# A change to a kernel

A Trainium2 kernel in raw Bass. Each change is traced through the code before it is run; then its result is given, and at the end why.

## The inputs

From the reference program:

~~~python
D_MODEL = 1024
BATCH = 1
SEQ = 512
DEPTH = 1
CHUNK = 64
Q_BLOCK = 128
FOX_HEADS = 8
FOX_HEAD_DIM = 64
FOX_WIDTH = FOX_HEADS * FOX_HEAD_DIM
GLA_HEADS = 4
GLA_KEY_DIM = 128
GLA_VAL_DIM = 256
GLA_QK_WIDTH = GLA_HEADS * GLA_KEY_DIM
GLA_V_WIDTH = GLA_HEADS * GLA_VAL_DIM
GLA_GATE_RANK = 16
GLA_GATE_TEMP = 16.0
GLA_NORM_EPS = 1e-5
PEER_HEADS = 8
PEER_N_KEYS = 128
PEER_N_EXPERTS = PEER_N_KEYS * PEER_N_KEYS
PEER_QUERY_DIM = 256
PEER_HALF = PEER_QUERY_DIM // 2
PEER_TOPK = 16
PEER_TOKEN_BLOCK = 128
ALPHA = (2.0 * DEPTH) ** 0.25
BETA = (8.0 * DEPTH) ** -0.25
LN_EPS = 1e-5
IN_SPLIT_SIZES = (FOX_WIDTH, FOX_WIDTH, FOX_WIDTH, FOX_HEADS,
                  GLA_QK_WIDTH, GLA_QK_WIDTH, GLA_V_WIDTH, GLA_V_WIDTH, GLA_GATE_RANK,
                  D_MODEL, D_MODEL)
IN_WIDTH = sum(IN_SPLIT_SIZES)
IN_SPLIT_POINTS = tuple(int(v) for v in np.cumsum(IN_SPLIT_SIZES)[:-1])
kernel_name = "hybrid_fox_gla_peer_block"
_drawn_inputs = setup_inputs
def setup_inputs(seed: int = 0) -> dict:
    key = jax.random.key(seed)
    ks = jax.random.split(key, 17)
    f32 = jnp.float32
    nrm = lambda k, shape: jax.random.normal(k, shape, f32)
    L = DEPTH
    return {
        "x": nrm(ks[0], (BATCH, SEQ, D_MODEL)),
        "w_in": nrm(ks[1], (L, D_MODEL, IN_WIDTH)) * D_MODEL ** -0.5,
        "fox_f_bias": 3.0 + 0.5 * nrm(ks[2], (L, FOX_HEADS)),
        "gla_gate_up": nrm(ks[3], (L, GLA_GATE_RANK, GLA_QK_WIDTH)) * GLA_GATE_RANK ** -0.5,
        "gla_gate_bias": 0.1 * nrm(ks[4], (L, GLA_QK_WIDTH)),
        "gla_norm_gain": 1.0 + 0.02 * nrm(ks[5], (L, GLA_HEADS, GLA_VAL_DIM)),
        "w_out_fox": nrm(ks[6], (L, FOX_WIDTH, D_MODEL)) * FOX_WIDTH ** -0.5,
        "w_out_gla": nrm(ks[7], (L, GLA_V_WIDTH, D_MODEL)) * GLA_V_WIDTH ** -0.5,
        "w_out": nrm(ks[8], (L, D_MODEL, D_MODEL)) * (D_MODEL ** -0.5 * BETA),
        "ln1_gain": 1.0 + 0.02 * nrm(ks[9], (L, D_MODEL)),
        "ln1_bias": 0.02 * nrm(ks[10], (L, D_MODEL)),
        "peer_w_query": nrm(ks[11], (L, D_MODEL, PEER_HEADS, PEER_QUERY_DIM)) * D_MODEL ** -0.5,
        "peer_sub_keys": nrm(ks[12], (L, PEER_HEADS, 2, PEER_N_KEYS, PEER_HALF)) * PEER_HALF ** -0.5,
        "peer_expert_u": nrm(ks[13], (L, PEER_N_EXPERTS, D_MODEL)) * D_MODEL ** -0.5,
        "peer_expert_v": nrm(ks[14], (L, PEER_N_EXPERTS, D_MODEL)) * BETA,
        "ln2_gain": 1.0 + 0.02 * nrm(ks[15], (L, D_MODEL)),
        "ln2_bias": 0.02 * nrm(ks[16], (L, D_MODEL)),
    }
def setup_inputs(seed=0):
    import zlib
    import numpy as np
    out = dict(_drawn_inputs(seed))
    spreads = {}
    factors = {'gla_norm_gain': 3.729, 'ln2_gain': 2.862, 'ln2_bias': 2.858}
    for name, (base, spread) in spreads.items():
        noise = np.random.default_rng([zlib.crc32(name.encode()), seed]).standard_normal(out[name].shape)
        drawn = base * np.exp(spread * noise) if base else spread * noise
        out[name] = __import__('jax').numpy.asarray(drawn.astype(out[name].dtype))
    for name, factor in factors.items():
        out[name] = (out[name] * factor).astype(out[name].dtype)
    return out
~~~

## The kernel

This version passes the check below. Parts that the changes do not touch are left out, as marked.

~~~python
from contextlib import ExitStack
import concourse.bass as bass
from concourse import mybir
ALU = mybir.AluOpType
ACT = mybir.ActivationFunctionType
AX = mybir.AxisListType
F32 = mybir.dt.float32
F32R = mybir.dt.float32r
BF16 = mybir.dt.bfloat16
U32 = mybir.dt.uint32
P = 128
D = 1024
S = 512
KC = D // P
# ... lines 15 to 23 left out
NKEY = 128
TOPK = 16
HP = 2 * PH
# ... lines 27 to 30 left out
QW = 1024
RING = 8
STAGE = 4
# ... lines 34 to 38 left out
DENSE = TB - 1
# ... lines 40 to 54 left out
CHUNK_PICKS = 8
FIRST_PICK = 6
LAST_PICK = 122
LN_FIRST = 123
TAIL_TILES = 5
# ... lines 60 to 69 stand in the diff
          ln1_gain, ln1_bias, ln2_gain, ln2_bias, keysT, expert_uT, expert_v, out):
    gate_dram = nc.dram_tensor("gate_scratch", [NKEY, P, ND], F32, kind="Internal").ap()
    act_dram = nc.dram_tensor("activation_scratch", [NKEY, P, S], F32, kind="Internal").ap()
    with ExitStack() as ctx:
        origin = (nc.sbuf_base + 127) // 128 * 128
        ctx.enter_context(nc.sbuf_tensor("arena", [P, (411 * KIB // 2 + 128) // 4], F32))
        def at(name, shape, dt, kib):
            return nc.alloc_sbuf_tensor_at(name, shape, dt, offset=origin + int(kib * KIB))
        stage = at("stage", [P, STAGE, QW], F32, 0)
        w_hi = at("w_hi", [P, RING, QW], F32R, 16)
        w_lo = at("w_lo", [P, RING, QW], F32R, 48)
        x_hi = at("x_hi", [P, KC, S], F32R, 80)
        x_lo = at("x_lo", [P, KC, S], F32R, 96)
        Q = 112
# ... lines 84 to 120 left out
        top_i = at("top_i", [P, TB, HP, TOPK], U32, Q + 40)
        keys = at("keys", [P, HP, NKEY], F32, Q + 52)
        score = at("score", [P, SC_SLOTS, TB, NKEY], F32, Q + 60)
        pairs = at("pairs", [P, PH, NCAND], F32, Q + 68)
        cand = at("cand", [P, PH, TOPK * TOPK], F32, Q + 68)
# ... lines 126 to 131 stand in the diff
        wt_lo = at("wt_lo", [P, WT, ND], F32R, Q + 69)
        ln_g2 = at("ln_g2", [P, D], F32, 80)
        ln_b2 = at("ln_b2", [P, D], F32, 84)
        E = Q + 80
        ident = at("ident", [P, P], F32, E)
# ... lines 137 to 139 left out
        iota_n = at("iota_n", [P, NKEY], F32, E + 1.5)
# ... lines 141 to 162 left out
        act_out = [at("act_out_a", [P, S], F32, Q + 56), at("act_out_b", [P, S], F32, Q + 58)]
# ... lines 164 to 179 left out
        bank = [ctx.enter_context(nc.psum_tensor(f"bank{i}", [P, 512], F32)) for i in range(8)]
# ... lines 181 to 183 left out
        def sem(name):
            return ctx.enter_context(nc.semaphore(name))
        landed = [sem(f"landed{i}") for i in range(STAGE)]
        hi_done, split_done, quarter_used = sem("hi_done"), sem("split_done"), sem("quarter_used")
        const_made, pool_step = sem("const_made"), sem("pool_step")
        xt_in = [sem(f"xt_in{i}") for i in range(5)]
        small_in, gate_up_in, bias_in, gla_gain_in, gain_in = sem("small_in"), sem("gate_up_in"), sem("bias_in"), sem("gla_gain_in"), sem("gain_in")
        xt_hi, xt_split = sem("xt_hi"), sem("xt_split")
        sel_made, sel_ready = sem("sel_made"), sem("sel_ready")
        small_done, glr_ready, ff_ready, cum_ready = sem("small_done"), sem("glr_ready"), sem("ff_ready"), sem("cum_ready")
        aux_done, proj_evac = sem("aux_done"), sem("proj_evac")
        la_ready, kdec_ready = sem("la_ready"), sem("kdec_ready")
        warm_made = sem("warm_made")
        ind_made, tot_turned, etot_ready = sem("ind_made"), sem("tot_turned"), sem("etot_ready")
        z_parts, later_ready, la_hi_done, la_split = sem("z_parts"), sem("later_ready"), sem("la_hi_done"), sem("la_split")
        fill_done, fill_evac = sem("fill_done"), sem("fill_evac")
        fox_logits, fox_max, fox_exp, fox_norm = sem("fox_logits"), sem("fox_max"), sem("fox_exp"), sem("fox_norm")
        fox_turned, fox_pT, fox_pv, fox_hi, fox_split = sem("fox_turned"), sem("fox_pT"), sem("fox_pv"), sem("fox_hi"), sem("fox_split")
        kv_done, state_done, o_read, o_evac = sem("kv_done"), sem("state_done"), sem("o_read"), sem("o_evac")
        rms_sqrt, silu_ready, o_gated = sem("rms_sqrt"), sem("silu_ready"), sem("o_gated")
        wout_done = sem("wout_done")
        oT_done, oT_hi, oT_split = sem("oT_done"), sem("oT_hi"), sem("oT_split")
        sig_ready, merged, m_hi_done, m_split = sem("sig_ready"), sem("merged"), sem("m_hi_done"), sem("m_split")
        x_in, ln_var, ln_sqrt, x1_ready, acc_ready = sem("x_in"), sem("ln_var"), sem("ln_sqrt"), sem("x1_ready"), sem("acc_ready")
        x1T_done, x1T_hi, x1T_split = sem("x1T_done"), sem("x1T_hi"), sem("x1T_split")
        q_evac, keys_in = sem("q_evac"), sem("keys_in")
        q_part, q_tokens, q_turned = sem("q_part"), sem("q_tokens"), sem("q_turned")
        sc_done, sc_evac, first_done = sem("sc_done"), sem("sc_evac"), sem("first_done")
        best_ready, gate_exp, eidx_ready = sem("best_ready"), sem("gate_exp"), sem("eidx_ready")
        zeros_made, zero_filled, scat_ready = sem("zeros_made"), sem("zero_filled"), sem("scat_ready")
        scattered = [sem(f"scattered{b}") for b in range(DENSE)]
        gathered = [sem(f"gathered{i}") for i in range(GATHER)]
        act_got = [sem(f"act_got{i}") for i in range(NPICK // CHUNK_PICKS)]
        picked, value_split = sem("picked"), sem("value_split")
        act_written = [sem("act_written_a"), sem("act_written_b")]
        gates_in = [sem(f"gates_in{i}") for i in range(UNITS_HELD)]
        act_in = [sem(f"act_in{i}") for i in range(UNITS_HELD)]
        gelu_done, wt_mul, wt_hi_done, wt_done = sem("gelu_done"), sem("wt_mul"), sem("wt_hi_done"), sem("wt_done")
# ... lines 222 to 227 stand in the diff
        first_query = first_wout + 8
        first_expert = first_query + HP
        first_value = first_expert + NKEY
        X_PIECES = [0, 1, 2, 4, 6, 8]
        PT_UNITS = ["fq", "fk", "z", "fv", "sfx", "tot"]
# ... lines 233 to 237 left out
        first_fill = 4 * STREAMED.index("gk")
        def fill_quarters_used(halves):
            used = 0
            for h in range(halves):
# ... lines 242 to 244 left out
                elif r == TB - 1:
                    used += 2
            return used
        def wait_fill(eng, p):
            name, r = FILL[p]
            if name == "gq":
                eng.wait_ge(quarter_used, first_fill + 4 + r + 1)
            elif r == TB - 1:
                eng.wait_ge(quarter_used, 4 * STREAMED.index(name) + 4)
            else:
                eng.wait_ge(fill_done, sum(q != "gq" and rr < TB - 1 for q, rr in FILL[:p + 1]))
# ... lines 256 to 261 left out
            return c + 1 if c < Q_LATE else c + 2
        def wait_product(eng, name, r):
            if name in AUX:
                eng.wait_ge(aux_done, 4 * AUX.index(name) + r + 1)
            else:
                by_column = name in ("fq", "fk", "gq")
# ... lines 268 to 277 stand in the diff
            def load(n, src, width=QW):
                if n >= STAGE:
                    wait_split(sp, n - STAGE)
                sp.dma_start(stage[:, n % STAGE, 0:width], src).then_inc(landed[n % STAGE], 16)
            def load_x(j):
                k = slice(X_PIECES[j], X_PIECES[j + 1])
                sp.dma_start(xT_raw[:, k, :], xT[:, k, :]).then_inc(xt_in[j], 16)
            def zero_fill(f):
                if f == 0:
                    sp.wait_ge(zeros_made, 1)
                u = NKEY * ND // P // FILLS
# ... lines 289 to 294 left out
            for n in range(first_expert):
# ... lines 296 to 319 left out
        def _(pool):
            steps = [0]
            def step(ins):
                steps[0] += 1
                ins.then_inc(pool_step, 1)
                pool.wait_ge(pool_step, steps[0])
# ... lines 326 to 348 left out
            def split_low(n, slot, width):
                pool.wait_ge(hi_done, n + 1)
                nc.gpsimd.tensor_tensor(w_lo[:, slot, 0:width], stage[:, slot % STAGE, 0:width],
                                        w_hi[:, slot, 0:width], ALU.subtract).then_inc(split_done, 1)
# ... lines 353 to 360 left out
            for n in range(1, first_expert):
# ... lines 362 to 368 left out
                fox = first_merge <= n < first_wout and (n - first_merge) % 4 == 3
# ... lines 370 to 386 left out
            def scatter_head(b, h):
# ... lines 388 to 391 left out
                for k in range(h * HEAD_PICKS, (h + 1) * HEAD_PICKS):
                    due = tiles_due(cells_sent[0])
                    if cells_sent[0] == 0 or due > tiles_due(cells_sent[0] - 1):
                        pool.wait_ge(quarter_used, first_expert + due)
# ... lines 396 to 408 left out
            pool.wait_ge(quarter_used, first_value)
            for k in range(4):
                gather_row(k)
            for parity in range(2):
                pool.wait_ge(act_written[parity], 16 * NKEY // 2)
# ... lines 414 to 416 left out
            for k in range(4, NPICK):
                gather_row(k)
                while acts_due < min(NPICK, 2 * k, k + 2 * CHUNK_PICKS):
                    gather_act(acts_due)
                    acts_due += 1
# ... lines 422 to 429 stand in the diff
            def columns(dst, a_hi, a_lo, kc=KC):
                n = quarter[0]
                pe.wait_ge(split_done, n + 1)
                s = n % RING
                for k in range(kc):
                    c = slice(k * P, (k + 1) * P)
                    ins = mm3(dst, w_hi[:, s, c], w_lo[:, s, c], a_hi[:, k, :], a_lo[:, k, :], k == 0, k == kc - 1)
                quarter[0] += 1
                return ins.then_inc(quarter_used, 1)
            def rows(dsts, a_hi, a_lo):
                for q in range(4):
                    n = quarter[0]
                    pe.wait_ge(split_done, n + 1)
                    s = n % RING
                    for kk in range(2):
                        k = 2 * q + kk
                        c = slice(kk * 512, kk * 512 + 512)
                        for t in range(TB):
                            r = slice(t * P, (t + 1) * P)
                            ins = mm3(dsts[t][:], a_hi[:, k, r], a_lo[:, k, r], w_hi[:, s, c], w_lo[:, s, c],
                                      k == 0, k == KC - 1)
                    ins.then_inc(quarter_used, 1)
# ... lines 452 to 457 left out
            for k in range(3):
                pe.wait_ge(xt_in[X_PIECES.index(k)], 16)
# ... lines 460 to 465 left out
            ins.then_inc(quarter_used, 1)
            quarter[0] += 1
            for k in range(3, KC):
                if k in X_PIECES:
                    pe.wait_ge(xt_in[X_PIECES.index(k)], 16)
                ins = mm(bank[7][0:SMALL, :], small_sb[:, k, :], xT_raw[:, k, :], start=False, stop=(k == KC - 1))
            ins.then_inc(small_done, 1)
            for u, name in enumerate(PT_UNITS):
# ... lines 474 to 487 left out
                elif name == "sfx":
                    pe.wait_ge(later_ready, 1)
                    for t in range(TB):
                        pe.wait_ge(la_split, t + 1)
                        mm(b[t][:], later_r[:], la_lo[:, t, :], start=True, stop=False)
                        mm(b[t][:], later_r[:], la_hi[:, t, :], start=False, stop=True).then_inc(aux_done, 1)
# ... lines 494 to 503 left out
            pe.wait_ge(proj_evac, 4 * PT_UNITS.index("sfx") + 3)
            def fill(i, quarters=range(4)):
                p, half = divmod(i, 2)
                name, r = FILL[p]
                dst = fill_bank[p]
                opens = half == 0 and quarters[0] == 0
# ... lines 510 to 662 left out
            for t in range(1, TB):
                for half in range(2):
                    for k in range(KC):
# ... lines 666 to 668 left out
                        if t == TB - 1 and k % 2 == 1:
                            ins.then_inc(quarter_used, 1)
# ... lines 671 to 691 left out
            ins.then_inc(quarter_used, Q_LATE)
            quarter[0] += Q_LATE
            pe.wait_ge(keys_in, 16)
            def key_scores(c, blocks):
                ts = range(TB) if blocks is None else range(blocks)
# ... lines 697 to 700 left out
            for c in range(Q_LATE, HP):
# ... lines 702 to 712 left out
                else:
                    if c == Q_LATE + 1:
                        pe.wait_ge(q_evac, Q_LATE + 2)
                        for j in range(Q_LATE):
                            ins = mm(bank[7][:, j * P:(j + 1) * P], qT[:, j, DENSE * P:S], keys[:, j, :], start=True, stop=True)
# ... lines 718 to 724 left out
            def score_tile(tile):
                n = first_expert + tile
                s = n % RING
                wait_split(pe, n)
                if tile >= 2:
                    pe.wait_ge(gelu_done, tile - 1)
# ... lines 731 to 739 stand in the diff
                s, w = n % RING, v % WT
                r, c = slice((b - 1) * P, b * P), slice(half * 512, half * 512 + 512)
                return mm3(bank[2 * b + half][:], wt_hi[:, w, r], wt_lo[:, w, r], w_hi[:, s, c], w_lo[:, s, c],
                           v == 0, v == NKEY - 1)
            for v in range(NKEY - TAIL_TILES):
# ... lines 745 to 749 left out
                ins.then_inc(quarter_used, 1)
            for v in range(NKEY - TAIL_TILES, NKEY):
                wait_split(pe, first_value + v)
            pe.wait_ge(wt_done, NKEY)
            for b in range(1, TB):
                for half in range(2):
                    for v in range(NKEY - TAIL_TILES, NKEY):
# ... lines 757 to 759 left out
        def _(sc):
            act_f = nc.scalar.activation
            steps = [0]
            def step(ins):
                steps[0] += 1
                ins.then_inc(act_step, 1)
                sc.wait_ge(act_step, steps[0])
            next_hi = [0]
            def round_quarter(n, slot, width, land, free):
                sc.wait_ge(landed[slot % STAGE], land)
                if free is not None:
                    sc.wait_ge(quarter_used, free)
                act_f(w_hi[:, slot, 0:width], stage[:, slot % STAGE, 0:width], ACT.Copy).then_inc(hi_done, 1)
# ... lines 773 to 780 stand in the diff
            sc.dma_start(gate_up_sb[GRANK:GRANK + 1, :], gate_bias).then_inc(gate_up_in, 16)
            sc.dma_start(f_bias, fox_f_bias.rearrange("a h -> h a")).then_inc(bias_in, 16)
            for k in range(KC):
                if k == 2:
                    ahead(0)
                if k in X_PIECES:
                    sc.wait_ge(xt_in[X_PIECES.index(k)], 16)
                act_f(x_hi[:, k, :], xT_raw[:, k, :], ACT.Copy).then_inc(xt_hi, 1)
            ahead(3)
            sc.wait_ge(const_made, 1)
            act_f(later_r[:], later[:], ACT.Copy).then_inc(later_ready, 1)
            sc.wait_ge(small_done, 1)
            act_f(glrT[0:GRANK, :], bank[7][32:32 + GRANK, :], ACT.Copy).then_inc(glr_ready, 1)
# ... lines 794 to 798 left out
            for u, name in enumerate(PT_UNITS):
                if name == "z":
                    sc.wait_ge(sel_made, 1)
                    act_f(head_sel[:], head_sel_raw[:], ACT.Copy).then_inc(sel_ready, 1)
                if name == "fv":
                    act_f(tmp[:, 0, 0:1], eps_col, ACT.Exp)
                for r in range(4):
# ... lines 806 to 812 left out
                    if name == "fq":
                        if r == 0:
                            sc.wait_ge(xt_split, KC)
                        act_f(fqT[:, r, :], b[:], ACT.Copy, scale=FD ** -0.5).then_inc(proj_evac, 1)
                    elif name == "fk":
                        act_f(fkT[:, r, :], b[:], ACT.Copy).then_inc(proj_evac, 1)
                    elif name == "fv":
                        act_f(fv[:, r, :], b[:], ACT.Copy).then_inc(proj_evac, 1)
                    elif name == "z" and r % 2 == 1:
# ... lines 822 to 831 left out
                        if r == 3:
                            for t in range(TB):
                                sc.wait_ge(la_ready, t + 1)
                                act_f(la_hi[:, t, :], la[:, t, :], ACT.Copy).then_inc(la_hi_done, 1)
# ... lines 836 to 842 left out
            def evac_fill(p):
                name, r = FILL[p]
                wait_fill(sc, p)
                if name == "gq":
                    act_f(gqT[:, r, :], fill_bank[p][:], ACT.Copy, scale=GK ** -0.5).then_inc(fill_evac, 1)
                elif name == "gg0":
                    act_f(silu_a[:, r, :], fill_bank[p][:], ACT.Silu).then_inc(fill_evac, 1)
                else:
# ... lines 851 to 853 left out
                    act_f(gv[:, r, c:c + 512], fill_bank[p][:], ACT.Copy).then_inc(fill_evac, 1)
            for i in range(NS + 5):
# ... lines 856 to 865 left out
                if i == 3:
                    sc.wait_ge(tot_turned, 1)
                    act_f(tiny[:, 80:80 + GH * NCH], bank[6][:, 0:GH * NCH], ACT.Copy).then_inc(etot_ready, 1)
# ... lines 869 to 910 left out
            for d in range(KC):
# ... lines 912 to 922 left out
                sc.wait_ge(quarter_used, first_merge + 4 * d + 2)
                act_f(sig_b[:, d % 2, :], b[1][:], ACT.Sigmoid).then_inc(sig_ready, 1)
            ahead(first_wout + 5)
            sc.wait_ge(quarter_used, first_wout)
# ... lines 927 to 932 left out
            def round_x1(t):
                for half in range(2):
                    sc.wait_ge(x1T_done, 2 * t + half + 1)
                    act_f(x_hi[:, 4 * half:4 * half + 4, t * P:(t + 1) * P],
                          bank[2 * t + half][:].rearrange("p (k t) -> p k t", k=4), ACT.Copy).then_inc(x1T_hi, 1)
# ... lines 938 to 946 left out
            def evac_scores(e):
                sc.wait_ge(sc_done, e)
                if e <= Q_LATE:
                    act_f(score[:, e - 1, 0:DENSE, :], score_bank[e - 1][:, 0:ND].rearrange("p (t n) -> p t n", t=DENSE),
                          ACT.Copy).then_inc(sc_evac, 1)
                elif e == Q_LATE + 1:
                    act_f(score[:, :, DENSE, :], bank[7][:].rearrange("p (c n) -> p c n", c=Q_LATE),
                          ACT.Copy).then_inc(sc_evac, 1)
                else:
                    c = e - 2
                    sc.wait_ge(first_done, max(score_event(c - SC_SLOTS), Q_LATE + 1))
                    act_f(score[:, c % SC_SLOTS, :, :], score_bank[c][:].rearrange("p (t n) -> p t n", t=TB),
                          ACT.Copy).then_inc(sc_evac, 1)
            for c in range(Q_LATE):
                sc.wait_ge(q_part, c + 1)
                act_f(qT[:, c, 0:ND], bank[c][:, 0:ND], ACT.Copy).then_inc(q_evac, 1)
# ... lines 963 to 965 left out
            sc.wait_ge(quarter_used, first_query + Q_LATE)
            act_f(tmp[:, 0, 0:Q_LATE * P], bank[7][:, 0:Q_LATE * P], ACT.Copy).then_inc(q_tokens, 1)
            for c in range(Q_LATE, HP):
                ahead(first_query + c + 5)
                if c == Q_LATE + 1:
                    sc.wait_ge(q_turned, 1)
                    act_f(qT[:, 0:Q_LATE, DENSE * P:S], bank[0][:, 0:Q_LATE * P].rearrange("p (c n) -> p c n", c=Q_LATE),
                          ACT.Copy).then_inc(q_evac, 1)
# ... lines 974 to 977 left out
                sc.wait_ge(quarter_used, first_query + c + 1)
                if c >= Q_SLOTS:
                    sc.wait_ge(sc_done, score_event(c - Q_SLOTS) if c >= Q_SLOTS + Q_LATE else Q_LATE + 1)
                act_f(qT[:, c % Q_SLOTS, :], q_bank[c][:], ACT.Copy).then_inc(q_evac, 1)
# ... lines 982 to 989 left out
            def gelu_tile(t):
                sc.wait_ge(quarter_used, first_expert + t + 1)
                if t >= 2:
                    sc.wait_ge(act_written[t % 2], 16 * (t // 2))
                act_f(act_out[t % 2][:], bank[t % 2][:], ACT.Gelu).then_inc(gelu_done, 1)
            def store_tile(t):
                sc.wait_ge(gelu_done, t + 1)
                sc.dma_start(act_dram[t], act_out[t % 2][:]).then_inc(act_written[t % 2], 16)
            def load_acts(u):
                for parity in range(2):
                    sc.wait_ge(act_written[parity], 16 * (2 * u + 2))
# ... lines 1001 to 1005 left out
                        sc.wait_ge(scattered[b], 16 * NPICK)
                sc.dma_start(gates[u % UNITS_HELD][:], gate_dram[UNIT * u:UNIT * u + UNIT].rearrange("c p t -> p c t")
                             ).then_inc(gates_in[u % UNITS_HELD], 16)
            def round_weight(v):
                sc.wait_ge(wt_mul, v + 1)
# ... lines 1011 to 1017 stand in the diff
                    round_weight(0)
# ... lines 1019 to 1025 stand in the diff
                    load_gates(0)
                    load_gates(1)
            load_acts(2)
            load_gates(2)
            for half in range(2):
                act_f(bank[half][:], x1[:, DENSE, half * 512:half * 512 + 512], ACT.Copy, scale=ALPHA).then_inc(acc_ready, 1)
# ... lines 1032 to 1034 left out
            for v in range(1, NKEY):
                round_weight(v)
                if v + 3 < NKEY:
                    ahead(first_value + v + 3)
# ... lines 1039 to 1051 left out
        def _(dve):
            v = nc.vector
            steps = [0]
            def step(ins):
                steps[0] += 1
                ins.then_inc(dve_step, 1)
                dve.wait_ge(dve_step, steps[0])
            v.memset(warm[:], 1.0).then_inc(warm_made, 1)
            for k in range(KC):
                dve.wait_ge(xt_hi, k + 1)
                v.tensor_tensor(x_lo[:, k, :], xT_raw[:, k, :], x_hi[:, k, :], ALU.subtract).then_inc(xt_split, 1)
                if k == 1:
                    dve.wait_ge(hi_done, 1)
                    v.tensor_tensor(w_lo[:, 0, :], stage[:, 0, :], w_hi[:, 0, :], ALU.subtract).then_inc(split_done, 1)
# ... lines 1066 to 1074 left out
            v.tensor_tensor(cum_parts[32:32 + FH, :], cum[:], cum_parts[0:FH, :], ALU.subtract).then_inc(cum_ready, 1)
# ... lines 1076 to 1083 left out
            for parts, raw, doubled in ((glr_parts, glrT, 64), (up_parts, gate_up_sb, 32)):
# ... lines 1085 to 1088 left out
                v.tensor_tensor(parts[rest:rest + GRANK + 1, :], raw[:], parts[0:GRANK + 1, :],
                                ALU.subtract).then_inc(z_parts, 1)
            for r in range(TB):
                dve.wait_ge(proj_evac, 8 + r + 1)
                v.scalar_tensor_tensor(out=la[:, r, :], in0=la[:, r, :], scalar=0.0, in1=tmp[:, r % 2, :],
                                       op0=ALU.min, op1=ALU.subtract).then_inc(la_ready, 1)
            for r in range(TB):
                dve.wait_ge(la_hi_done, r + 1)
                v.tensor_tensor(la_lo[:, r, :], la[:, r, :], la_hi[:, r, :], ALU.subtract).then_inc(la_split, 1)
            NS = FH * TB
            for i in range(NS + 5):
                r = (i - FILL_LAG) // 2
                if i % 2 == 0 and 0 <= r < TB:
                    dve.wait_ge(proj_evac, 4 * PT_UNITS.index("sfx") + r + 1)
# ... lines 1103 to 1115 left out
                if i >= 5 and (i - 5) % 8 == 7:
                    c = (i - 5) // 8
                    dve.wait_ge(fox_hi, c + 1)
                    v.tensor_tensor(f_lo[:, c, :], bank[5 + c % 2][:], f_hi[:, c, :], ALU.subtract).then_inc(fox_split, 1)
# ... lines 1120 to 1130 left out
            for r in range(NCH // 2):
                for h in range(GH):
                    dve.wait_ge(kv_done, 4 * (2 * r + h // 2) + 4)
                    for a in range(2):
# ... lines 1135 to 1140 left out
                        else:
                            dve.wait_ge(state_done, n if a else n - 2 * GH + 2)
                            v.scalar_tensor_tensor(out=state[:, a, h, :], in0=state[:, 1 - a, h, :],
                                                   scalar=etot[:, h, 2 * r + a:2 * r + a + 1], in1=kv,
                                                   op0=ALU.mult, op1=ALU.add).then_inc(state_done, 1)
# ... lines 1146 to 1159 left out
            for k in range(KC):
                dve.wait_ge(oT_hi, k + 1)
                v.tensor_tensor(o_lo[:, k, :], bank[k][:], o_hi[:, k, :], ALU.subtract).then_inc(oT_split, 1)
            def split_merged(d):
                dve.wait_ge(m_hi_done, d + 1)
                v.tensor_tensor(m_lo_parts[d // 4][:, d % 4, :], sig_b[:, d % 2, :], m_hi[:, d, :],
                                ALU.subtract).then_inc(m_split, 1)
            for d in range(KC):
                b = bank[4 * (d % 2):4 * (d % 2) + 4]
                dve.wait_ge(sig_ready, 2 * d + 2)
                dve.wait_ge(quarter_used, first_merge + 4 * d + 4)
                v.tensor_tensor(sig_a[:, d % 2, :], sig_a[:, d % 2, :], b[3][:], ALU.mult)
                step(v.tensor_tensor(sig_b[:, d % 2, :], sig_b[:, d % 2, :], b[2][:], ALU.mult))
                v.tensor_tensor(sig_b[:, d % 2, :], sig_a[:, d % 2, :], sig_b[:, d % 2, :], ALU.add).then_inc(merged, 1)
# ... lines 1174 to 1181 left out
            def norm_apply(src, t, gain, bias, var, sqrt, done, parts=1):
# ... lines 1183 to 1187 left out
                for part in range(parts):
                    c = slice(part * D // parts, (part + 1) * D // parts)
                    v.scalar_tensor_tensor(out=src[:, c], in0=src[:, c], scalar=sd[:, t:t + 1], in1=bias[:, c],
                                           op0=ALU.mult, op1=ALU.add).then_inc(done, 1)
            def split_x1(t):
                for half in range(2):
                    dve.wait_ge(x1T_hi, 2 * t + half + 1)
                    k = slice(4 * half, 4 * half + 4)
                    v.tensor_tensor(x_lo[:, k, t * P:(t + 1) * P], bank[2 * t + half][:].rearrange("p (k t) -> p k t", k=4),
                                    x_hi[:, k, t * P:(t + 1) * P], ALU.subtract).then_inc(x1T_split, 1)
            dve.wait_ge(x_in, 16)
            dve.wait_ge(gain_in, 32)
            for t in range(TB):
                for half in range(2):
                    if t < TB - 1:
                        dve.wait_ge(wout_done, 2 * t + half + 1)
                    else:
                        dve.wait_ge(quarter_used, first_wout + 4 * half + 4)
# ... lines 1206 to 1216 left out
            def add_pick(k):
                dve.wait_ge(gathered[k % GATHER], 16 * (k // GATHER + 1))
                for half in range(2):
                    c = slice(half * 512, half * 512 + 512)
                    if k >= 1:
                        dve.wait_ge(picked, 2 * k - 1 + half)
                    v.scalar_tensor_tensor(out=acc0[:, c] if k == NPICK - 1 else bank[half][:], in0=gat[:, k % GATHER, c],
                                           scalar=weight[:, k:k + 1], in1=bank[half][:],
                                           op0=ALU.mult, op1=ALU.add).then_inc(picked, 1)
            def weigh_picks(c):
                r = slice(c * CHUNK_PICKS, (c + 1) * CHUNK_PICKS)
                dve.wait_ge(act_got[c], 16 * CHUNK_PICKS)
                step(v.tensor_tensor(weight[:, r], weight[:, r], g0[:, r], ALU.mult))
            clock, next_split = [FIRST_BEST_US], [POOL_TILES]
            def split_value(tile):
                n = first_expert + tile
                dve.wait_ge(hi_done, n + 1)
                v.tensor_tensor(w_lo[:, n % RING, :], stage[:, n % STAGE, :], w_hi[:, n % RING, :],
                                ALU.subtract).then_inc(value_split, 1)
            def passed(us):
                clock[0] += us
                while next_split[0] <= clock[0] / TILE_US + 3:
                    split_value(next_split[0])
                    next_split[0] += 1
                    clock[0] += 1.25
            def top16(vals, idx, src, rows_n):
                us = 0.2 * rows_n
                for a in range(rows_n):
                    ins = v.max(vals[:, a, 0:8], src[:, a, :])
                step(ins)
                passed(us)
                for a in range(rows_n):
                    ins = v.max_index(idx[:, a, 0:8], vals[:, a, 0:8], src[:, a, :])
                step(ins)
                passed(1.6 * us)
                for a in range(rows_n):
                    ins = v.match_replace(src[:, a, :], vals[:, a, 0:8], src[:, a, :], NEG_REPLACE)
                step(ins)
                passed(1.6 * us)
# ... lines 1256 to 1297 left out
            def second_level(t):
                top16(best, pos, pairs, PH)
                v.tensor_tensor(ijg[:, t % 2, 2, :].rearrange("p (h k) -> p h k", h=PH), best[:],
                                best[:, :, 0:1].broadcast_to(heads), ALU.subtract).then_inc(best_ready, 1)
# ... lines 1302 to 1326 left out
            def finish_gates(t):
# ... lines 1328 to 1332 left out
                dst = g0 if t == DENSE else scat_gate[:, t, :]
                step(v.tensor_tensor(dst.rearrange("p (h k) -> p h k", h=PH), gx, share, ALU.mult))
            def add_earlier_heads(t):
# ... lines 1336 to 1345 left out
                v.tensor_tensor(scat_gate[:, t, TOPK:NPICK], scat_gate[:, t, TOPK:NPICK], weight[:, TOPK:NPICK],
                                ALU.add).then_inc(scat_ready, 1)
            def cells(dst, t, width):
                step(v.tensor_scalar(spare[:], spare[:], float(width), float(t * P), ALU.mult, ALU.add))
                step(v.tensor_scalar(spare[:], spare[:], token[:], None, ALU.add))
                return v.tensor_copy(dst, spare[:])
            def expert_numbers(t):
                step(v.scalar_tensor_tensor(out=spare[:], in0=ijg[:, t % 2, 0, :], scalar=float(NKEY), in1=ijg[:, t % 2, 1, :],
                                            op0=ALU.mult, op1=ALU.add))
# ... lines 1355 to 1357 left out
            for t in range(TB):
# ... lines 1359 to 1362 left out
                finish_gates(t)
                if t < DENSE:
                    add_earlier_heads(t)
                    cells(scat_idx[:, t, :], t, ND).then_inc(scat_ready, 1)
                else:
# ... lines 1368 to 1374 stand in the diff
                if k == 0:
                    dve.wait_ge(gates_in[u % UNITS_HELD], 16 * (u // UNITS_HELD + 1))
                    dve.wait_ge(act_in[u % UNITS_HELD], 16 * (u // UNITS_HELD + 1))
                a = act[u % UNITS_HELD][:, k, :]
                v.tensor_tensor(a, a, gates[u % UNITS_HELD][:, k, :], ALU.mult).then_inc(wt_mul, 1)
            def weight_low(w):
                dve.wait_ge(wt_hi_done, w + 1)
                v.tensor_tensor(wt_lo[:, w % WT, :], act[w // UNIT % UNITS_HELD][:, w % UNIT, :], wt_hi[:, w % WT, :],
                                ALU.subtract).then_inc(wt_done, 1)
            split_value(NKEY)
            weigh(0)
            for tile in range(NKEY + 1, NKEY + 3):
                split_value(tile)
            for w in range(NKEY):
                if w + 1 < NKEY:
                    weigh(w + 1)
                weight_low(w)
                if w + 3 < NKEY and on_vector(NKEY + w + 3):
                    split_value(NKEY + w + 3)
# ... lines 1394 to 1424 left out
    at = [sum(widths[:i]) for i in range(len(widths))]
# ... lines 1426 to 1465 left out
~~~

## The check

Each version is built for the chip and then run in the instruction-level simulator with its race detector on. The run must end, and the outputs must be finite and agree with the reference within bounds. A version can fail by a data race, a semaphore race, a deadlock, NaN or inf, wrong values, a read of memory that it has not written, or a refusal by the build. The simulator fills memory that was never written with NaN and refuses most reads of bytes that still belong to an earlier tile.

## Change 1, to the kernel above

~~~diff
--- before.py
+++ after.py
@@ -60,10 +60,17 @@
 WARM = 3
 FIRST_SCATTER = 13
 SLOW_CELLS = 150
+PAIR_FIRST, PAIRS = 56, 32
+PAIR_END = PAIR_FIRST + 2 * PAIRS
+COMBINE_AT = PAIR_FIRST - 4
+HALF = S // 2
+HK = KC // 2
 def picks_by(v):
     return max(0, min(NPICK, (v - FIRST_PICK + 1) * NPICK // (LAST_PICK - FIRST_PICK + 1)))
 def tiles_due(cell):
     return FIRST_SCATTER + min(cell, SLOW_CELLS) * 5 // 16 + max(0, cell - SLOW_CELLS) * 3 // 11
+def product_at(q, part):
+    return max(7 * q - 1, 0) if part == 0 else 7 * q + 7 if part == 6 else 7 * q + part
 def on_vector(tile):
     return tile >= POOL_TILES
 def build(nc, xT, x, mix_stream, fox_stream, small_w, fox_f_bias, gate_up, gate_bias, gla_gain,
@@ -126,6 +133,11 @@
         scat_idx = at("scat_idx", [P, DENSE, NPICK], U32, Q + 76)
         scat_gate = at("scat_gate", [P, DENSE, NPICK], F32, Q + 77.5)
         gat = at("gat", [P, GATHER, D], F32, 80)
+        mix_hi = [at(f"mix_hi{j}", [P, HK, HALF], F32R, Q + 20 + 8 * j) for j in range(4)]
+        mix_lo = [at(f"mix_lo{j}", [P, HK, HALF], F32R, Q + 24 + 8 * j) for j in range(4)]
+        x_part = [at(f"x_part{j}", [P, HK, HALF], F32, Q + 60 + 4 * j) for j in range(4)]
+        w_sum = at("w_sum", [P, 2, 4, 512], F32, Q + 60)
+        kept = at("kept", [P, 4, HALF], F32, Q + 52)
         gates = [at(f"gates{i}", [P, UNIT, ND], F32, q) for i, q in enumerate((Q + 20, Q + 26, Q + 44))]
         act = [at(f"act{i}", [P, UNIT, ND], F32, q) for i, q in enumerate((Q + 32, Q + 38, Q + 52))]
         wt_hi = at("wt_hi", [P, WT, ND], F32R, Q + 60)
@@ -222,6 +234,9 @@
         ffn_done = sem("ffn_done")
         ln2_in, ln2_var, ln2_sqrt, y_ready, y_out = sem("ln2_in"), sem("ln2_var"), sem("ln2_sqrt"), sem("y_ready"), sem("y_out")
         act_step, dve_step = sem("act_step"), sem("dve_step")
+        mix_made, mix_rounded, mix_split = sem("mix_made"), sem("mix_rounded"), sem("mix_split")
+        sum_made, part_hi, part_done = sem("sum_made"), sem("part_hi"), sem("part_done")
+        prod_done, kept_done, joined = sem("prod_done"), sem("kept_done"), sem("joined")
         n_proj = 9 * 4
         first_merge = n_proj
         first_wout = first_merge + 4 * KC
@@ -268,10 +283,16 @@
                 eng.wait_ge(quarter_used, 4 * STREAMED.index(name) + (r + 1 if by_column else 4))
         def wait_split(eng, n):
             tile = n - first_expert
-            if on_vector(tile):
-                eng.wait_ge(value_split, sum(on_vector(k) for k in range(tile + 1)))
+            if PAIR_FIRST <= tile < PAIR_END:
+                eng.wait_ge(part_done, 7 * ((tile - PAIR_FIRST) // 2 + 1))
+            elif on_vector(tile):
+                eng.wait_ge(value_split, sum(on_vector(k) and not PAIR_FIRST <= k < PAIR_END for k in range(tile + 1)))
             else:
                 eng.wait_ge(split_done, n + 1 - sum(on_vector(k) for k in range(tile + 1)))
+        def part_slot(q, part):
+            group = ((first_expert + PAIR_FIRST) // 4 + q) % 2
+            slot = 4 * group + part // 2
+            return slot, slice(part % 2 * 512, part % 2 * 512 + 512)
         block = ctx.enter_context(nc.Block())
         @block.sync
         def _(sp):
@@ -422,8 +443,10 @@
         @block.tensor
         def _(pe):
             mm, tr = nc.tensor.matmul, nc.tensor.transpose
-            def mm3(dst, l_hi, l_lo, r_hi, r_lo, first, last):
-                mm(dst, l_lo, r_hi, start=first, stop=False)
+            def mm3(dst, l_hi, l_lo, r_hi, r_lo, first, last, used_before=0):
+                ins = mm(dst, l_lo, r_hi, start=first, stop=False)
+                if used_before:
+                    ins.then_inc(quarter_used, used_before)
                 mm(dst, l_hi, r_lo, start=False, stop=False)
                 return mm(dst, l_hi, r_hi, start=False, stop=last)
             quarter = [0]
@@ -731,9 +754,53 @@
                 for c in range(KC):
                     w = slice(c * P, (c + 1) * P)
                     ins = mm3(bank[tile % 2][:], w_hi[:, s, w], w_lo[:, s, w], x_hi[:, c, :], x_lo[:, c, :],
-                              c == 0, c == KC - 1)
+                              c == 0, c == KC - 1, 2 if tile == PAIR_END and c == 0 else 0)
                 ins.then_inc(quarter_used, 1)
-            for tile in range(NKEY):
+            low, high = slice(0, HALF), slice(HALF, S)
+            moving = [(x_hi[:, 0:HK, low], x_lo[:, 0:HK, low]), (mix_hi[0], mix_lo[0]), (x_hi[:, HK:KC, low], x_lo[:, HK:KC, low]),
+                      (mix_hi[2], mix_lo[2]), (x_hi[:, HK:KC, high], x_lo[:, HK:KC, high]), (mix_hi[1], mix_lo[1]),
+                      (mix_hi[3], mix_lo[3])]
+            chain_bank, side_bank, last_bank = [bank[2], bank[3]], [bank[4], bank[5]], [bank[6], bank[7]]
+            def product(q, part, dst, opens):
+                slot, half = part_slot(q, part)
+                pe.wait_ge(part_done, 7 * q + part + 1)
+                b_hi, b_lo = moving[part]
+                for k in range(HK):
+                    c = slice(half.start + k * P, half.start + (k + 1) * P)
+                    for w, m in ((w_lo, b_hi), (w_hi, b_lo), (w_hi, b_hi)):
+                        first = opens and k == 0 and w is w_lo
+                        ins = mm(dst[:, 0:HALF], w[:, slot, c], m[:, k, :], start=first,
+                                 stop=k == HK - 1 and w is w_hi and m is b_hi, skip_group_check=not opens)
+                        if part == 1 and q >= 1 and first:
+                            ins.then_inc(quarter_used, 2)
+                return ins.then_inc(prod_done, 1)
+            def first_product(q):
+                if q >= 2:
+                    pe.wait_ge(gelu_done, PAIR_FIRST + 2 * (q - 1))
+                product(q, 0, chain_bank[q % 2], True)
+            def pair_products(q):
+                chain, side, last = chain_bank[q % 2], side_bank[q % 2], last_bank[q % 2]
+                if q >= 2:
+                    pe.wait_ge(joined, 3 * (q - 2) + 2)
+                product(q, 1, last, True)
+                product(q, 2, side, True)
+                pe.wait_ge(kept_done, 4 * q + 1)
+                product(q, 3, chain, False)
+                pe.wait_ge(kept_done, 4 * q + 2)
+                product(q, 4, last, False)
+                pe.wait_ge(kept_done, 4 * q + 3)
+                product(q, 5, chain, False)
+                if q + 1 < PAIRS:
+                    first_product(q + 1)
+                pe.wait_ge(kept_done, 4 * q + 4)
+                product(q, 6, chain, False)
+            for tile in range(PAIR_FIRST):
+                score_tile(tile)
+            pe.wait_ge(mix_split, 4)
+            first_product(0)
+            for q in range(PAIRS):
+                pair_products(q)
+            for tile in range(PAIR_END, NKEY):
                 score_tile(tile)
             def value_part(v, b, half):
                 n = first_value + v
@@ -773,8 +840,15 @@
             def ahead(n):
                 for m in range(next_hi[0], n + 1):
                     fox = first_merge <= m < first_wout and (m - first_merge) % 4 == 3
-                    round_quarter(m, m % RING, 512 if fox else QW, 16 * (m // STAGE + 1),
-                                  m - RING + 1 if m >= RING else None)
+                    tile = m - first_expert
+                    free = m - RING + 1 if m >= RING else None
+                    if PAIR_FIRST <= tile < PAIR_END:
+                        continue
+                    if PAIR_END <= tile < PAIR_END + 4:
+                        free = first_expert + PAIR_END - 2
+                    elif PAIR_END + 4 <= tile < PAIR_END + 8:
+                        free = first_expert + PAIR_END
+                    round_quarter(m, m % RING, 512 if fox else QW, 16 * (m // STAGE + 1), free)
                 next_hi[0] = max(next_hi[0], n + 1)
             sc.dma_start(small_sb[:], small_w).then_inc(small_in, 16)
             sc.dma_start(gate_up_sb[0:GRANK, :], gate_up).then_inc(gate_up_in, 16)
@@ -1011,7 +1085,68 @@
                 if v >= WT:
                     sc.wait_ge(quarter_used, first_value + v - WT + 1)
                 act_f(wt_hi[:, v % WT, :], act[v // UNIT % UNITS_HELD][:, v % UNIT, :], ACT.Copy).then_inc(wt_hi_done, 1)
+            def round_part(q, part):
+                n = first_expert + PAIR_FIRST + 2 * q + (part == 6)
+                slot, half = part_slot(q, part)
+                if q >= 2:
+                    sc.wait_ge(prod_done, product_at(q - 2, part) + 1)
+                else:
+                    sc.wait_ge(quarter_used, first_expert + PAIR_FIRST - 4 + 4 * q)
+                if part in (0, 2, 6):
+                    sc.wait_ge(landed[n % STAGE], 16 * (n // STAGE + 1))
+                    src = stage[:, n % STAGE, 0:512] if part == 0 else stage[:, n % STAGE, 512:1024]
+                else:
+                    made = (1, 3, 4, 5).index(part)
+                    sc.wait_ge(sum_made, 4 * q + made + 1)
+                    src = w_sum[:, q % 2, made, :]
+                act_f(w_hi[:, slot, half], src, ACT.Copy).then_inc(part_hi, 1)
+            def keep(q, which):
+                part, b = ((0, bank[2 + q % 2]), (1, bank[6 + q % 2]), (3, bank[2 + q % 2]), (5, bank[2 + q % 2]))[which]
+                sc.wait_ge(prod_done, product_at(q, part) + 1)
+                if q >= 1:
+                    sc.wait_ge(joined, 3 * (q - 1) + (1, 3, 2, 3)[which])
+                act_f(kept[:, which, :], b[:, 0:HALF], ACT.Copy).then_inc(kept_done, 1)
+            def gelu_first(q):
+                sc.wait_ge(joined, 3 * q + 2)
+                act_f(act_out[0][:], act_out[0][:], ACT.Gelu).then_inc(gelu_done, 1)
+            def gelu_second(q):
+                t = PAIR_FIRST + 2 * q + 1
+                sc.wait_ge(prod_done, product_at(q, 6) + (1 if q + 1 < PAIRS else 0))
+                sc.wait_ge(act_written[1], 16 * (t // 2))
+                act_f(act_out[1][:, 0:HALF], bank[2 + q % 2][:, 0:HALF], ACT.Gelu)
+                sc.wait_ge(joined, 3 * q + 3)
+                act_f(act_out[1][:, HALF:S], act_out[1][:, HALF:S], ACT.Gelu).then_inc(gelu_done, 1)
+            def scalar_pair(q):
+                more = q + 1 < PAIRS
+                if more:
+                    round_part(q + 1, 0)
+                    round_part(q + 1, 1)
+                keep(q, 1)
+                if more:
+                    round_part(q + 1, 2)
+                    round_part(q + 1, 3)
+                keep(q, 2)
+                if more:
+                    round_part(q + 1, 4)
+                gelu_first(q)
+                store_tile(PAIR_FIRST + 2 * q)
+                if more:
+                    round_part(q + 1, 5)
+                keep(q, 3)
+                if more:
+                    round_part(q + 1, 6)
+                    keep(q + 1, 0)
+                else:
+                    ahead(first_expert + PAIR_END + 3)
+                gelu_second(q)
+                store_tile(PAIR_FIRST + 2 * q + 1)
             for t in range(NKEY):
+                if PAIR_FIRST <= t < PAIR_END:
+                    if t == PAIR_FIRST:
+                        keep(0, 0)
+                    if (t - PAIR_FIRST) % 2 == 0:
+                        scalar_pair((t - PAIR_FIRST) // 2)
+                    continue
                 if t in EXP_AT:
                     exp_gates(EXP_AT[t])
                 if t == NKEY - 1:
@@ -1019,7 +1154,15 @@
                 gelu_tile(t)
                 ahead(first_expert + t + 4)
                 store_tile(t)
+                if t == COMBINE_AT:
+                    for j in range(4):
+                        sc.wait_ge(mix_made, 4)
+                        act_f(mix_hi[j][:], x_part[j][:], ACT.Copy).then_inc(mix_rounded, 1)
+                if t == PAIR_FIRST - 2:
+                    for part in range(7):
+                        round_part(0, part)
                 if t == NKEY - 8:
+                    sc.wait_ge(quarter_used, first_expert + PAIR_END)
                     load_acts(0)
                     load_acts(1)
                 if t == NKEY - 4:
@@ -1368,7 +1511,84 @@
                     v.tensor_copy(eidx[:], spare[:])
                     cells(aidx[:], t, S).then_inc(eidx_ready, 1)
                 passed(3.0)
-            for tile in range(next_split[0], NKEY):
+            def combine_tokens():
+                low, high = slice(0, HALF), slice(HALF, S)
+                for j, (ks, ts) in enumerate(((slice(0, HK), low), (slice(0, HK), high), (slice(HK, KC), high), (slice(HK, KC), low))):
+                    ins = v.tensor_tensor(x_part[j][:], x_hi[:, ks, ts], x_lo[:, ks, ts], ALU.add)
+                    if j == 3:
+                        step(ins)
+                    passed(1.25)
+                step(v.tensor_tensor(x_part[0][:], x_part[1][:], x_part[0][:], ALU.subtract))
+                passed(1.25)
+                step(v.tensor_tensor(x_part[1][:], x_part[2][:], x_part[1][:], ALU.subtract))
+                passed(1.25)
+                step(v.tensor_tensor(x_part[2][:], x_part[2][:], x_part[0][:], ALU.subtract))
+                passed(1.25)
+                v.tensor_tensor(x_part[3][:], x_part[3][:], x_part[2][:], ALU.subtract).then_inc(mix_made, 4)
+            def weight_sums(q):
+                n = first_expert + PAIR_FIRST + 2 * q
+                a, b = stage[:, n % STAGE, :], stage[:, (n + 1) % STAGE, :]
+                sums = w_sum[:, q % 2, :, :]
+                dve.wait_ge(landed[n % STAGE], 16 * (n // STAGE + 1))
+                dve.wait_ge(landed[(n + 1) % STAGE], 16 * ((n + 1) // STAGE + 1))
+                v.tensor_tensor(sums[:, 0, :], b[:, 0:512], b[:, 512:1024], ALU.add).then_inc(sum_made, 1)
+                dve.wait_ge(sum_made, 4 * q + 1)
+                v.tensor_tensor(sums[:, 1, :], sums[:, 0, :], a[:, 0:512], ALU.subtract).then_inc(sum_made, 1)
+                dve.wait_ge(sum_made, 4 * q + 2)
+                v.tensor_tensor(sums[:, 2, :], a[:, 512:1024], sums[:, 1, :], ALU.subtract).then_inc(sum_made, 1)
+                v.tensor_tensor(sums[:, 3, :], a[:, 0:512], b[:, 0:512], ALU.subtract).then_inc(sum_made, 1)
+            def part_low(q, part):
+                n = first_expert + PAIR_FIRST + 2 * q + (part == 6)
+                slot, half = part_slot(q, part)
+                if part in (0, 2, 6):
+                    src = stage[:, n % STAGE, 0:512] if part == 0 else stage[:, n % STAGE, 512:1024]
+                else:
+                    src = w_sum[:, q % 2, (1, 3, 4, 5).index(part), :]
+                dve.wait_ge(part_hi, 7 * q + part + 1)
+                v.tensor_tensor(w_lo[:, slot, half], src, w_hi[:, slot, half], ALU.subtract).then_inc(part_done, 1)
+            def join(q, which):
+                t = PAIR_FIRST + 2 * q
+                if which == 0:
+                    dve.wait_ge(prod_done, product_at(q, 2) + 1)
+                    dve.wait_ge(kept_done, 4 * q + 1)
+                    dve.wait_ge(act_written[0], 16 * (t // 2))
+                    v.tensor_tensor(act_out[0][:, 0:HALF], bank[4 + q % 2][:, 0:HALF], kept[:, 0, :], ALU.add).then_inc(joined, 1)
+                elif which == 1:
+                    dve.wait_ge(prod_done, product_at(q, 4) + 1)
+                    dve.wait_ge(kept_done, 4 * q + 3)
+                    v.tensor_tensor(act_out[0][:, HALF:S], bank[6 + q % 2][:, 0:HALF], kept[:, 2, :], ALU.add).then_inc(joined, 1)
+                else:
+                    dve.wait_ge(kept_done, 4 * q + 4)
+                    dve.wait_ge(act_written[1], 16 * (t // 2))
+                    v.tensor_tensor(act_out[1][:, HALF:S], kept[:, 3, :], kept[:, 1, :], ALU.add).then_inc(joined, 1)
+            combine_tokens()
+            for tile in range(next_split[0], PAIR_FIRST):
+                split_value(tile)
+            for j in range(4):
+                dve.wait_ge(mix_rounded, j + 1)
+                v.tensor_tensor(mix_lo[j][:], x_part[j][:], mix_hi[j][:], ALU.subtract).then_inc(mix_split, 1)
+            dve.wait_ge(mix_split, 4)
+            weight_sums(0)
+            for part in range(7):
+                part_low(0, part)
+            for q in range(PAIRS):
+                more = q + 1 < PAIRS
+                if more:
+                    weight_sums(q + 1)
+                    part_low(q + 1, 0)
+                    part_low(q + 1, 1)
+                join(q, 0)
+                if more:
+                    part_low(q + 1, 2)
+                    part_low(q + 1, 3)
+                join(q, 1)
+                if more:
+                    part_low(q + 1, 4)
+                    part_low(q + 1, 5)
+                join(q, 2)
+                if more:
+                    part_low(q + 1, 6)
+            for tile in range(PAIR_END, NKEY):
                 split_value(tile)
             def weigh(w):
                 u, k = divmod(w, UNIT)
~~~

### Trace

1. Hunks in order.
- Constants: `PAIR_FIRST, PAIRS = 56, 32`, so `PAIR_END` = 120, `COMBINE_AT` = 52, `HALF` = 256, `HK` = 4. New function `product_at`.
- Arena: `mix_hi`/`mix_lo` fill Q+20 to Q+52, `x_part` and `w_sum` both fill Q+60 to Q+76, and `kept` fills Q+52 to Q+56.
- Nine new semaphores.
- `wait_split` gains a pair branch on `part_done`, and its `value_split` count skips pair tiles. `part_slot` is new.
- `mm3` gains `used_before`.
- PE: seven products per pair in banks 2 to 7, with plain score tiles 0–55 and 120–127.
- Scalar: `ahead` skips pair tiles and changes two `free` values. `round_part`, `keep`, `gelu_first`, `gelu_second` and `scalar_pair` are new. There is a wait before `load_acts(0)`.
- Vector: `combine_tokens`, `weight_sums`, `part_low`, `join`, then `split_value` for 120–127.

2. Is the seven-product algebra right? The stage halves are A11, A12 (tile 2q) and A21, A22 (tile 2q+1). The sums are S1 = A21+A22, S2 = S1−A11, S4 = A12−S2, S3 = A11−A21. The tokens become T1 = B12−B11, T3 = B22−B12, T2 = B22−T1, and `x_part[3]` = B21−T2.
- Side plus `kept[0]` gives A12·B21 + A11·B11.
- `last` plus `kept[2]` gives S1·T1 + S4·B22 + A11·B11 + S2·T2.
- `kept[3]` plus `kept[1]` adds S3·T3 and S1·T1.
- The chain ends by adding A22·(B21−T2).
All four quadrants come out correctly.

3. Does `product_at` match issue order? PE issues (0,0) at 0, parts 1–5 of pair 0 at 1–5, (1,0) at 6 and (0,6) at 7. Pair 1 then takes 8–12, (2,0) takes 13 and (1,6) takes 14. The formula gives 7·1−1 = 6, 7·0+7 = 7 and 7·1+7 = 14. For pair 31 no later first product is issued, so its part 6 is the 224th increment. `gelu_second` adds 0 there and waits for 224, which is reachable.

4. Ring slots. `first_merge` = 36, `first_wout` = 68, `first_query` = 76, `first_expert` = 92. Tile 56 is n = 148, and 148//4 = 37, so pair 0 uses slots 4–7. Their earlier users are n = 140–143, and `round_part(0, …)` waits `quarter_used` for 92+52 = 144, which covers them. Pair 1 uses slots 0–3 and waits for 148, covering n = 144–147. From q = 2 the wait is on the same slot half's product two pairs back.

5. `quarter_used` totals: 148 after tile 55, plus 2 at the first matmul of `product(q, 1)` for q = 1..31, giving 210. Tile 120's first matmul adds 2 (212), and its end adds 1 (213). TensorE matmuls complete in program order, as the Trainium skill's page "TensorE: Matmul & The Clock Gate" states, so 210 proves pair 30 done and 212 proves pair 31 done. Tiles 120–123 (slots 4–7, pair 30's) wait for 92+118 = 210, and tiles 124–127 wait for 212. Both agree.

6. Could PE overwrite a partial sum before it is read? `keep(q, 0)` raises `kept_done` to 4q+1 before `product(q, 3, chain, False)`; 4q+2 precedes part 4, 4q+3 part 5, and 4q+4 part 6. Reuse of a chain bank at q = 2 waits `gelu_done` for 58, which pair 0's `gelu_second` supplies (56+2). Side and last wait for `joined` 3(q−2)+2. Only the opening products carry `start`, so the later ones add onto set bits. The bank handoffs hold.

7. Does the pair pipeline itself lock? In a middle trip, scalar's `keep(q, 1)` needs `joined` 3(q−1)+3, and DVE's `join(q-1, 2)` stands before `weight_sums(q+1)`. DVE's `join(q, 1)` needs `kept_done` 4q+3, which scalar reaches after rounding parts 0–3 of q+1. `gelu_first` follows that join. `part_low(q+1, 5)` needs a rounding that scalar issues before `keep(q, 3)`, which feeds `join(q, 2)`. No cycle appears inside the pairs.

8. Staging and reuse of bytes. SP loads n = 152 after `part_done` 7, and every stage read of pair 0 precedes that count. `weight_sums(0)` overwrites `x_part` only after `mix_split` 4, which follows all four `mix_rounded` increments. `w_sum` alternates by q%2, and DVE has waited on each `part_hi` before reusing a slot. `kept` reuse is guarded by the `joined` values in `keep`. The earlier owners of Q+20 to Q+52 are partly declared in left-out lines, so no finding rests on them. `EXP_AT` is left out as well.

9. Which waits depended on the increments that `ahead` now skips? `round_quarter` ends `ACT.Copy).then_inc(hi_done, 1)`, once per n. The pair branch executes `continue`, and `round_part` increments `part_hi` instead. So n = 148..211, 64 quarters, no longer raise `hi_done`. After tile 55 it stands at 148.

10. Who consumes `hi_done` afterwards? `split_value` has no hunk and still reads `dve.wait_ge(hi_done, n + 1)`. For tile 120, n = 212, so it waits for 213. Scalar's `ahead(first_expert + PAIR_END + 3)` during pair 31 rounds tiles 120–123 and brings `hi_done` only to 152. `wait_split` was adjusted for the skipped tiles, but this wait was not.

11. Can later rounding make up the missing 61? After `store_tile` of tile 119, scalar reaches t = 120 and first waits at `load_acts(0)`'s new `quarter_used` 212, then in turn at `gelu_tile`, if the order is by t. In code order `gelu_tile(120)` comes first: `sc.wait_ge(quarter_used, first_expert + t + 1)` needs 213, and only afterwards comes `ahead(first_expert + t + 4)`. PE's `score_tile(120)` starts with `wait_split(pe, n)`, which needs a `value_split` increment that DVE issues only after its wait for 213 on `hi_done`. PE's `used_before` increment of 2 sits behind that same wait, leaving `quarter_used` at 210.

12. The cycle is therefore DVE on `hi_done` 213, PE on `value_split`, scalar on `quarter_used` 213. SP cannot help, since it only loads stages. Nothing in the added code raises `hi_done` elsewhere.

13. Weighing: the pair arithmetic, slots and PSUM handoffs close on printed lines, and no earlier race is established. The stop at tile 120 follows on every schedule. The forecast is a hang just after the last pair, with DVE waiting for a count that scalar can no longer reach.

Verdict before the run: it deadlocks (chance of passing: 3 in 100).

### Result

The version deadlocked.

~~~text
DeadlockException: Deadlock detected!
simulate(): machine quiescent with 14 timeline(s) still parked — deadlock:
  Core 0: PE waits for DVE, DVE waits for ACT, ACT waits for PE.
  Core 0: PE is stuck at I-10874 (EventSemaphore, just before kernel.py:447): value_split (Sem215) is 42 and must be >= 43. DVE I-19961 (TensorTensor, kernel.py:1377) would add 1, but DVE is stuck at it; 135 more instructions would add to it.
  Core 0: DVE is stuck at I-19961 (TensorTensor, kernel.py:1377): hi_done (Sem104) is 152 and must be >= 213. ACT I-16362 (Activation
~~~

## Trying a fix

Steps 9 to 11 found it. The message's DVE line gives `hi_done` 152 against 213, its PE line `value_split` 42 against 43; the ACT line is cut. `split_value` must discount the 64 skipped quarters from tile 120 on, making tile 120's count 149.

~~~diff
--- before.py
+++ after.py
@@ -1374,5 +1374,5 @@
             def split_value(tile):
                 n = first_expert + tile
-                dve.wait_ge(hi_done, n + 1)
+                dve.wait_ge(hi_done, n + 1 - (2 * PAIRS if tile >= PAIR_END else 0))
                 v.tensor_tensor(w_lo[:, n % RING, :], stage[:, n % STAGE, :], w_hi[:, n % RING, :],
                                 ALU.subtract).then_inc(value_split, 1)
~~~

The 149th increment of `hi_done` is tile 120's own rounding, and later tiles, value tiles included, keep the same offset of 64. DVE then raises `value_split` to 43, PE reaches 213 on `quarter_used`, and scalar goes on. Pool's `split_low` serves earlier quarters and needs no change. The risk is what the stop hid: the bytes that `load_acts` and `load_gates` reuse, the value phase and the accuracy of the combined products. Printed waits appear to cover the reuse. Chance of passing: 86 in 100.

The patched version passed the check.

The run confirms that with the shifted threshold DVE passes tile 120, that the score tail and the value phase run to the end with outputs within bounds, and that the reuse of bytes raises no failure; the patched version was not run on a chip. The patch cures the fault: each wait still names its own quarter's rounding, and it gives up no overlap and no part of the change. No other printed wait on `hi_done` needs the offset.

## Why change 1 failed

The threshold `n + 1` stands for quarter n's own rounding only while each index up to n raises the semaphore once. In the passing kernel every quarter went through `round_quarter`, so `n + 1` in `split_value` was exact; the new `continue` in `ahead` ended that. A chip would hang too (not run): the code fixes the arithmetic, and the Trainium skill's page "Debugging Trainium Hangs" names unsatisfiable semaphore waits as a cause.

The trace in hindsight. Steps 9 and 10 decided it, and steps 11 and 12 name the three engines that the message shows.

Step 11 holds a false statement: it says that scalar at t = 120 "first waits at `load_acts(0)`'s new `quarter_used` 212"; `gelu_tile(t)` stands before that line and waits for 213. The same step corrects this. Step 12's "it only loads stages" is too broad, since SP also runs `load_x` and `zero_fill`, but no printed line of SP raises `hi_done`.

The patched version passes with only this line altered, so the pair algebra, slots and bank handoffs of steps 2 to 8 raised no failure in the simulator. Step 8 draws no finding on the earlier owners of Q+20 to Q+52, which are partly declared in left-out lines.

To carry over. When a change routes some iterations around the instruction that raises a counting semaphore, recount every wait on that semaphore whose threshold counts the skipped increments, including waits in functions the diff does not touch.
